# A change to a kernel

A Trainium2 kernel in raw Bass. Each change is traced through the code before it is run; then its result is given, and at the end why.

## The inputs

From the reference program:

~~~python
D_MODEL = 1024
BATCH = 1
SEQ = 512
DEPTH = 2
GRID_W = 64
CTX_LEN = 256
N_MIXERS = 2
RMS_EPS = 1e-6
RW_HEAD = 64
RW_WIDTH = D_MODEL
RW_HEADS = RW_WIDTH // RW_HEAD
W_LORA = 64
A_LORA = 64
RW_IN_COLS = 4 * RW_WIDTH + 2 * (W_LORA + A_LORA)
RW_MIX_COLS = 3 * RW_WIDTH + 2 * (W_LORA + A_LORA)
GN_EPS = 64e-5
DA_HEADS = 8
DA_HEAD = 64
DA_VHEAD = 2 * DA_HEAD
DA_QW = DA_HEADS * 2 * DA_HEAD
DA_VW = DA_HEADS * DA_VHEAD
DA_GW = DA_VW
DA_IN_COLS = 2 * DA_QW + DA_VW + DA_GW
SUBLN_EPS = 1e-5
ROPE_THETA = 10000.0
ROPE_FREQS = DA_HEAD // 4
Q_BLOCK = 128
N_A = (DEPTH + 1) // 2
N_B = DEPTH // 2
EPS = 1e-6
N_MOD = 9
GROUP_W = 256
MIX_W = 4 * GROUP_W
FNET_HEADS = 4
FNET_HD = GROUP_W // FNET_HEADS
MLA_HEADS = 4
QK_NOPE = 64
QK_ROPE = 32
AXIS_ROPE = QK_ROPE // 2
V_HD = 64
Q_RANK = 192
KV_RANK = 128
ROPE_BASE = 10000.0
SGU_HEADS = 4
SGU_HD = GROUP_W // SGU_HEADS
SGU_CHUNK = 128
POOL_WINDOWS = (2, 4, 8, 16)
POOL_GROUPS = len(POOL_WINDOWS)
D_FF = 2816
OFF_F = 0
def setup_inputs(seed=0):
    out = dict(first_inputs(seed))
    for name, value in second_inputs(seed + 1).items():
        if name != "x":
            out[name + "_2"] = value
    return out
def setup_inputs(seed=0):
    import zlib
    import numpy as np
    out = dict(_drawn_inputs(seed))
    spreads = {}
    factors = {'norm_g': 6.042,
     'rw_w2': 44.588,
     'rw_a0': 7.036,
     'rw_a2': 7.198,
     'rw_gn_g': 64.0,
     'rw_gn_b': 64.0,
     'da_qn': 42.377,
     'da_kn': 49.826,
     'da_lam': 8.0,
     'da_subln': 177.336,
     'ctx_2': 64.0,
     'c_ctx_2': 20.191,
     'g_ffn1_2': 21.368,
     'g_q_2': 200.0,
     'w_uq_2': 10.314,
     'g_kv_2': 200.0,
     'g_sgu_2': 29.208,
     'b_sgu_2': 200.0,
     's_pool_2': 22.52,
     'g_ffn2_2': 22.216,
     'rw_kk': 6.877,
     'b_ada_2': 8.0,
     'w13_ffn1_2': 4.157,
     'w2_ffn1_2': 4.194,
     'g_mix_2': 6.58,
     'w_in_2': 2.972,
     'w_fnet_2': 23.799,
     'w_ukv_2': 3.398,
     'w_sgu_2': 8.0,
     'w_pool_2': 8.0,
     'w_out_2': 2.939,
     'w13_ffn2_2': 4.161,
     'w2_ffn2_2': 4.17}
    for name, (base, spread) in spreads.items():
        noise = np.random.default_rng([zlib.crc32(name.encode()), seed]).standard_normal(out[name].shape)
        drawn = base * np.exp(spread * noise) if base else spread * noise
        out[name] = jnp.asarray(drawn.astype(out[name].dtype))
    for name, factor in factors.items():
        out[name] = (out[name] * factor).astype(out[name].dtype)
    return out
~~~

## The kernel

This version passes the check below. Parts that the changes do not touch are left out, as marked.

~~~python
import math
from contextlib import ExitStack
import concourse.bass as bass
import numpy as np
from concourse import mybir
from concourse.alu_op_type import AluOpType as ALU
F32 = mybir.dt.float32
F32R = mybir.dt.float32r
ACT = mybir.ActivationFunctionType
AX = mybir.AxisListType.X
P = 128
D = 1024
KT = D // P
LAT = 512
CTX = 256
T = LAT + CTX
NB = T // P
CH = 64
NCH = T // CH
HD = 64
PAIRS = 8
D_FF = 2816
DA_HEADS = 8
FT = D_FF // P
# ... lines 25 to 29 left out
PSUM_BANK = 512
# ... lines 31 to 37 left out
    row, col = np.arange(P)[:, None], np.arange(P)[None, :]
# ... lines 39 to 41 left out
    def rotation(n, half, start=0):
# ... lines 43 to 55 left out
    row, col = np.arange(P)[:, None] % CH, np.arange(CH)[None, :]
# ... lines 57 to 87 left out
    cs = [np.block([[m, z], [z, m]]) for m in (np.cos(ang), np.sin(ang))]
    t["dft_head"] = np.concatenate(cs, 1).astype(np.float32)
    for name, L in (("dft_lat", LAT), ("dft_ctx", CTX)):
# ... lines 91 to 97 left out
        for c0, L in BOTH:
# ... lines 99 to 104 left out
    out, at = {}, 0
# ... lines 106 to 120 left out
(MU_R, MU_K, MU_V, W0_F, W0_B, A0_F, A0_B, KKW, KAW, RKW, GNG, GNB) = range(12)
# ... lines 122 to 144 left out
SHARED = {
# ... lines 146 to 152 left out
    "g_hi_ready0": "ada_row_done0",
# ... lines 154 to 160 stand in the diff
    "qk_rstd_broadcast": "pair_w_ready",
# ... lines 162 to 181 left out
    "pair_w_ready_v": "mix_table1_ready",
# ... lines 183 to 188 stand in the diff
    "w_sums_made": "t_ready",
    "products_copied": "x_ready",
    "products_added": "u_copied",
# ... lines 192 to 196 left out
    def at(self, i, k):
        return self.per * i + (self.base + k)
class Chain:
    def __init__(self, eng, own, i=0, before=()):
        self.eng, self.own, self.i, self.count = eng, own, i, dict(before)
    def mark(self, ins, sig=None):
        sig = sig or self.own
# ... lines 204 to 206 left out
    def __call__(self, ins, sig=None):
        sig = self.mark(ins, sig)
        self.eng.wait_ge(sig.h, sig.at(self.i, self.count[sig]))
    def end(self, before={}):
        for sig, n in self.count.items():
# ... lines 212 to 215 left out
        self.K, self.C, self.at, self.buf = K, C, at, [b[:, 0:C] for b in buf]
        sig = K.sig
        self.sq_ready, self.acc_ready, self.sum_done = sig("squares_ready"), sig("squares_added"), sig("norm_sum_done")
        self.std_ready, self.rec_ready, self.rstd_done = sig("norm_std_ready"), sig("norm_rstd_ready"), sig("norm_rstd_broadcast")
# ... lines 220 to 238 left out
        mm, PS, at = self.K.nc.tensor.matmul, self.K.PS, self.at
# ... lines 240 to 251 left out
class Kernel:
    def __init__(self, nc, stack, dram):
        self.nc, self.stack, self.dram = nc, stack, dram
# ... lines 255 to 259 left out
        self.phase_at, _ = offsets(phase_tables())
# ... lines 261 to 265 left out
        self.PS = stack.enter_context(nc.psum_tensor("banks", [P, 8 * PSUM_BANK], F32))
        self.landing, = self.place("all", [("landing", 4096, F32, 44672)])
        self.land = [self.landing[:, 2048 * s:2048 * s + 2048] for s in range(2)]
    def sb(self, scope, name, n, dt=F32):
        return scope.enter_context(self.nc.sbuf_tensor(name, [P, n], dt))
# ... lines 271 to 281 left out
        self.HN = self.sb(scope, f"x_normed_{tag}", KT * T)
# ... lines 283 to 286 left out
    def overlay(self, tag, sizes):
        return [self.nc.alloc_sbuf_tensor_at(f"{name}_{tag}", [P, n], F32R, offset=self.mixer_at + 4 * at)[:, :] for name, n, at in sizes]
# ... lines 289 to 291 left out
        for _ in range(n):
            self.nc.tensor.matmul(self.PS[:, b * 512:b * 512 + 256], self.const("ident"), self.consts[:, 0:256], start=True, stop=True)
    def sig(self, name, per=1):
        s = self.signals[name]
        s.per = per
        return s
    def advance(self, turns, *sigs):
        for s in sigs:
            s.base += s.per * turns
# ... lines 301 to 304 left out
        at, n = self.const_at[name]
        return self.consts[:, at:at + n]
    def par(self, name):
        at, n = PARAM_AT[name]
        return self.params[:, at:at + n]
    def x3(self, t):
        return t[:, :].rearrange("p (k n) -> p k n", n=T)
    def carve(self, region, sizes):
        out, at = [], 0
# ... lines 314 to 318 left out
    def opening(self):
        nc, PS = self.nc, self.PS
        X, HN = self.x3(self.X), self.x3(self.HN)
        TILES = 4
# ... lines 323 to 325 left out
        W_pair = self.ring[:, 0:4096].rearrange("p (k n) -> p k n", n=512)
        U, _ = self.carve(self.rwkv_arena()[9], [3 * 772, 772])
# ... lines 328 to 336 left out
        bank = lambda b, n=512: PS[:, b * 512:b * 512 + n]
        row_bank, turn_bank, rstd_bank = bank(6, P), bank(7, P), 4
        mm, tt = nc.tensor.matmul, nc.vector.tensor_tensor
        sig = self.sig
        consts_loaded, params_loaded, x_loaded = sig("consts_loaded", 16), sig("params_loaded", 16), sig("x_loaded", 32)
        wkv_loaded, lw_ready = sig("wkv_consts_loaded", 16), sig("lora_in_ready", 16)
        pair_w = [sig(n, 16) for n in ("pair_w_ready", "pair_w_ready_r", "pair_w_ready_v", "pair_w_ready_g")]
        w_ready = [sig(f"first_w_ready{n}", 16) for n in range(TILES)]
        silu_ready, zeroed = sig("silu_ready"), sig("silu_zeroed")
        rows_done, rows_copied, turned, added = sig("ada_row_done0", 4), sig("ada_row_copied0"), sig("ada_transposed0"), sig("ada_tile_out0")
        sq_ready, acc_ready = sig("squares_ready"), sig("squares_added")
# ... lines 348 to 354 stand in the diff
            def _(sp):
                sp.dma_start(self.consts[:, :], self.dram["consts"]).then_inc(consts_loaded.h, 16)
                sp.dma_start(self.params[:, :], self.dram["params"]).then_inc(params_loaded.h, 16)
                sp.dma_start(X[:, :, 0:LAT], self.dram["x_t"]).then_inc(x_loaded.h, 16)
                sp.dma_start(X[:, :, LAT:T], self.dram["ctx_t"]).then_inc(x_loaded.h, 16)
# ... lines 360 to 375 left out
        with nc.Block() as block:
# ... lines 377 to 386 left out
            def _(pe):
# ... lines 388 to 414 left out
                pe.wait_ge(lw_ready.h, lw_ready.at(0, 16))
                for k in range(KT):
                    pe.wait_ge((hn_a, hn_v)[k % 2].h, (hn_a, hn_v)[k % 2].at(k // 2, 1))
# ... lines 418 to 424 stand in the diff
                act.wait_ge(consts_loaded.h, consts_loaded.at(0, 16))
# ... lines 426 to 436 left out
                nc.scalar.activation(std[:, 0:NB], bank(rstd_bank, NB), ACT.Sqrt, bias=eps, scale=1.0 / D).then_inc(std_ready.h, 1)
                for n in range(TILES):
                    take_rows(n)
                act.wait_ge(gain_ready.h, gain_ready.at(0, 1))
                for k in range(0, KT, 2):
                    act.wait_ge(hat_ready.h, hat_ready.at(0, k + 1))
# ... lines 443 to 449 stand in the diff
            def _(dve):
                L = Chain(dve, own)
# ... lines 452 to 464 left out
                for k in range(KT):
                    tt(HN[:, k], X[:, k], bank(rstd_bank, T), ALU.mult).then_inc(hat_ready.h, 1)
                for n in range(TILES):
                    add_bias(n)
                L(nc.vector.scalar_tensor_tensor(A, scale, 1.0, gain.unsqueeze(2).broadcast_to([P, KT, 2]), ALU.add, ALU.mult), gain_ready)
                dve.wait_ge(hat_ready.h, hat_ready.at(0, KT))
                for k in range(1, KT, 2):
# ... lines 472 to 487 stand in the diff
        n_hn, n_ring, n_y = KT * T, 2 * FT * 256, KT * T
        YHt, YLt, WHt, WLt = self.overlay(name, [
            ("y_hi", n_hn, 0), ("y_lo", n_y, n_hn + n_ring + n_y), ("o_w_hi", 4096, n_hn + n_ring + 2 * n_y), ("o_w_lo", 4096, n_hn + n_ring + 2 * n_y + 4096)])
        YH, YL = (t[:, 0:KT * C].rearrange("p (k n) -> p k n", n=C) for t in (YHt, YLt))
        WH, WL = (t.rearrange("p (s k n) -> p s k n", s=2, n=256) for t in (WHt, WLt))
        land = [self.land[g % 2].rearrange("p (k n) -> p k n", n=256) for g in range(G)]
# ... lines 494 to 496 left out
        sig, mm = self.sig, nc.tensor.matmul
        w_ready, own = [sig("w_ready0", 16), sig("w_ready1", 16)], sig("dve_order")
        w_hi, w_lo, y_hi, y_lo = sig("w_hi_ready0"), sig("w_lo_ready0"), sig("x_hi_ready"), sig("x_lo_ready")
        tile_done, tile_out = sig("tile_done0"), sig("group_out0")
        bank = lambda m, c0, n: PS[:, 2 * (m % 4) * 512 + c0:2 * (m % 4) * 512 + c0 + n]
# ... lines 502 to 601 left out
        nc, PS, X = self.nc, self.PS, self.x3(self.X)
# ... lines 603 to 619 left out
        for kind, u in units:
# ... lines 621 to 632 left out
        for kind, u in units:
# ... lines 634 to 646 left out
        splits_at, nxt = [], RING
# ... lines 648 to 656 left out
            ("w_hi", RING * 512, F32R), ("w_lo", RING * 512, F32R), ("ffn_tiles", 3 * 384 + 2 * T, F32),
# ... lines 658 to 661 left out
        land = self.land
# ... lines 663 to 672 left out
        half = self.small[:, 32:48].rearrange("p (k c) -> p k c", c=2)
        tt, stt, mm = nc.vector.tensor_tensor, nc.vector.scalar_tensor_tensor, nc.tensor.matmul
        bank = lambda b, n=H: PS[:, b * 512:b * 512 + n]
        spans = [(0, C)] if C <= 512 else [(0, H), (H, H)]
        sig = self.sig
        gain_ready, half_ready, own = sig("norm_gain_ready"), sig("half_gate_ready"), sig("dve_order")
        hat_ready, full_ready, hi_ready, lo_ready = sig("normed_ready"), sig("norm_out_ready"), sig("x_hi_ready"), sig("x_lo_ready")
        sums_made, sums_hi, sums_lo = sig("x_sums_made"), sig("x_sums_hi"), sig("x_sums_lo")
        w_ready = [sig(f"w_ready{s}", 16) for s in range(2)]
        whi, wlo, wsum, slot_done, out_done = sig("w_hi_ready0"), sig("w_lo_ready0"), sig("w_sums_made"), sig("tile_done0"), sig("group_out0")
# ... lines 683 to 685 left out
        for kind, u in units:
# ... lines 687 to 1000 left out
    def final(self, gain):
        nc, PS, X = self.nc, self.PS, self.x3(self.X)
# ... lines 1003 to 1017 left out
    def shift(self, L, U, tmp, out, mu):
        nc = self.nc
        L(nc.vector.tensor_tensor(tmp[:, 0:770], U[:, 0:770], U[:, 2:772], ALU.add))
# ... lines 1021 to 1032 stand in the diff
        levels = self.const("levels").rearrange("p (l n) -> p l n", n=2 * CH)
# ... lines 1034 to 1040 stand in the diff
        Kt, Rt, kb, bb = KR[:, 0], KR[:, 1], two(a[7]), two(a[8])
        rest, W_, W2, spare = a[9], *self.carve(self.ring, [4096, 256, 6912])
        Wp = W_.rearrange("p (k n) -> p k n", n=512)
        U, past_u = self.carve(self.X, [3 * 772, 3828])
        U = U.rearrange("p (j n) -> p j n", n=772)
        tmp, r, k, kkn, aD, E2, sq = self.carve(rest, [772, T, T, T, 2 * T, 2 * NCH * 65, T])
# ... lines 1047 to 1051 left out
        with_own, without = (E2[:, 0, :, 1:65], E2[:, 1, :, 0:64]), (E2[:, 0, :, 0:64], E2[:, 1, :, 1:65])
# ... lines 1053 to 1066 left out
        more = self.small[:, 64:64 + 56].rearrange("p (i n) -> p i n", n=7)
        pair = self.par("pair").rearrange("p (i n) -> p i n", n=12)
        bank = lambda b, n=512: PS[:, b * 512:b * 512 + n]
        banks2 = lambda b: PS[:, b * 512:b * 512 + 1024].rearrange("p (h n) -> p h n", n=512)
        half = lambda x: slice(HD * x, HD * x + HD)
# ... lines 1072 to 1074 left out
        sig = self.sig
        w_ready, lw_ready, pads, more_ready = [sig(n, 16) for n in ("pair_w_ready", "pair_w_ready_r", "pair_w_ready_v", "pair_w_ready_g")], sig("lora_w_ready", 16), sig("pads_zeroed"), sig("pair_params_ready")
        proj_done, u_copied, gate_ready = sig("proj_done", 4), sig("u_copied", 3), sig("gate_silu_ready")
        lora_done, rates_ready, fac_ready = sig("lora_done", 4), sig("rates_ready", 4), sig("rate_gains_ready", 2)
        ls_ready, exp_ready = sig("log_decay_ready", 2), sig("exps_ready", 4)
# ... lines 1080 to 1089 left out
        hat_done, hat_ready = sig("hat_done", 4), sig("hat_ready", 4)
# ... lines 1091 to 1093 left out
        o_done, o_copied, rt_ready, mk_summed = sig("o_done", 16), sig("o_copied", 2), sig("rt_ready", 2), sig("mk_summed", 2)
        scan_done, state_ready = sig("scan_done", 44), sig("state_ready", 22)
        oscan_done, o_ready, osum_done = sig("o_scan_done", 2), sig("o_ready"), sig("o_sum_done")
        o_centred, osq_ready, ovar_done, ostd_ready = sig("o_centred"), sig("o_square_ready"), sig("o_var_done"), sig("o_std_ready")
        orec_ready, obc_done, o_scaled = sig("o_rstd_ready"), sig("o_rstd_broadcast", 2), sig("o_scaled")
        pair_done = sig("pair_done")
        shifted_in, tanh_ready = sig("lora_shifted"), sig("lora_tanh_ready")
# ... lines 1101 to 1106 stand in the diff
        rows = spare[:, 0:2 * P].rearrange("p (s n) -> p s n", n=P)
# ... lines 1108 to 1111 left out
        own = sig("dve_order")
        mm, tt, stt = nc.tensor.matmul, nc.vector.tensor_tensor, nc.vector.scalar_tensor_tensor
        steps = [(s, d) for s in range(1, NCH) for d in range(2)]
        K_, R_, V_, G_ = range(4)
        columns_of = {K_: 1, R_: 0, V_: 2, G_: 3}
        proj_bank = {K_: 6, R_: 4, V_: 6, G_: 4}
        lora_bank = lambda i, q: (2, 4, 2 if i else 0, 4 if i else 2)[q]
        with nc.Block() as block:
            @block.sync
            def _(sp):
                for i in range(PAIRS):
                    for j in range(4 if i else 0):
                        c = columns_of[j] * P
                        sp.wait_ge(proj_done.h, proj_done.at(i - 1, j + 1))
                        sp.dma_start(Wp[:, :, c:c + P], self.dram["rw_pair"][i][:, :, c:c + P]).then_inc(w_ready[j].h, 16)
# ... lines 1127 to 1133 stand in the diff
                    if n == 1:
                        sp.wait_ge(o_done.h, o_done.at(PAIRS - 1, 16))
# ... lines 1136 to 1139 left out
                    if n == 4:
# ... lines 1141 to 1146 stand in the diff
                for pad in (U[:, :, 0:1], U[:, :, LAT + 1:LAT + 3], U[:, :, T + 3:T + 4]):
# ... lines 1148 to 1159 left out
            @block.tensor
# ... lines 1161 to 1174 stand in the diff
                        ins = mm(PS[:, b * 512 + c0:b * 512 + c0 + n], W2[HD * d:HD * d + HD, w * P:w * P + P],
                                 LW[HD * d:HD * d + HD, w, c0:c0 + n], start=True, stop=True)
                        if c0:
                            ins.then_inc(lora_done.h, 1)
                        yield n / 597
                def head_sum(b, src, done):
                    for c0, n in BOTH:
                        ins = mm(PS[:, b * 512 + c0:b * 512 + c0 + n], blk, src[:, c0:c0 + n], start=True, stop=True)
                        if c0:
                            ins.then_inc(done.h, 1)
                        yield n / 597
# ... lines 1186 to 1198 left out
                def beside_scan(i, nxt, gn):
# ... lines 1200 to 1216 left out
                    if i is not None:
                        pe.wait_ge(rates_ready.h, rates_ready.at(nxt, 1))
                    yield from lora(nxt, 2)
                    pe.wait_ge(rates_ready.h, rates_ready.at(nxt, 1 if i is None else 2))
                    yield from lora(nxt, 3)
# ... lines 1222 to 1228 stand in the diff
                        yield next(receptance)
                    if gn is not None:
                        pe.wait_ge(osq_ready.h, osq_ready.at(gn, 1))
                        pe.wait_ge(o_centred.h, o_centred.at(gn, 1))
# ... lines 1233 to 1268 left out
                def beside_last_scan(i):
                    yield from outputs(i)
# ... lines 1271 to 1277 stand in the diff
                    yield from head_stats(2, sq, ovar_done)
                    pe.wait_ge(o_centred.h, o_centred.at(i - 1, 1))
# ... lines 1280 to 1286 left out
                def first_products(i, e, j):
                    for q in range(4):
                        d, src, ba, col = q % 2, (kb, bb)[q // 2], 4 * e + 2 * (q // 2), 128 * (q % 2)
# ... lines 1290 to 1434 left out
                def scan_of(i, fill):
                    pe.wait_ge(block_ready.h, block_ready.at(i, 1))
                    owed = -sum(next(fill) for _ in range(3))
                    pe.wait_ge(block_ready.h, block_ready.at(i, 2))
                    for n, (s, d) in enumerate(steps):
                        if n >= 2:
                            pe.wait_ge(state_ready.h, state_ready.at(i, n - 1))
                        to, before = ORDER[d][s], ORDER[d][s - 1]
# ... lines 1443 to 1450 stand in the diff
                        ds_ = [d for d in range(2) if ORDER[d][0] != c]
# ... lines 1452 to 1459 left out
                        pass
# ... lines 1461 to 1467 stand in the diff
                    for _ in head_stats(2, sq, ovar_done):
# ... lines 1469 to 1481 left out
            def _(act):
# ... lines 1483 to 1487 left out
                def take_columns(n):
                    act.wait_ge(turned.h, turned.at(n, 1))
                    nc.scalar.copy(mods[:, 4 * n:4 * n + 4], bank(7, P).rearrange("p (j c) -> p j c", c=32)[:, :, 0:2]).then_inc(cols_taken.h, 1)
                def take_projection(i, j):
                    act.wait_ge(proj_done.h, proj_done.at(i, j + 1))
# ... lines 1493 to 1501 stand in the diff
                def streams_of(i, gn):
                    for q in range(4):
                        if q == (0 if i == 0 else 2):
                            take_projection(i, K_)
# ... lines 1506 to 1511 stand in the diff
                    for d in range(2):
                        act.wait_ge(ls_ready.h, ls_ready.at(i, d + 1))
# ... lines 1514 to 1518 left out
                        deviations(gn)
# ... lines 1520 to 1525 stand in the diff
                    act.wait_ge(proj_done.h, proj_done.at(i, 4))
                    if gn is not None:
                        act.wait_ge(pair_done.h, pair_done.at(gn, 1))
                    nc.scalar.activation(Gs[i % 2], bank(4, T), ACT.Silu).then_inc(gate_ready.h, 1)
                def blocks_of(i):
# ... lines 1531 to 1537 left out
                    for l in range(5):
# ... lines 1539 to 1541 left out
                        for e in range(2):
                            if l <= 2:
# ... lines 1544 to 1546 left out
                                nc.scalar.copy(Vt[e][:, l].rearrange("p h n -> p (h n)"), bank(4 * e + 2)[:, 2 * P:3 * P]).then_inc(tm_ready.h, 1)
                            if l == 3:
# ... lines 1549 to 1554 stand in the diff
                        act.wait_ge(xz_done.h, xz_done.at(i, 32 + 4 * e + 4))
                        nc.scalar.copy(dst[:, :, 0:2].rearrange("p b x h n -> p b (x h n)"), src[:, :, 0:2 * P])
                        nc.scalar.mul(dst[:, :, 2:4].rearrange("p b x h n -> p b (x h n)"), src[:, :, 2 * P:4 * P], -1.0).then_inc(hat_ready.h, 1)
                    for e in range(2):
                        take_hats(e, 0, 2, 4 * e + 2, e + 1)
                    for e in range(2):
                        act.wait_ge(y_done.h, y_done.at(i, 2 * e + 2))
                        nc.scalar.copy(GK[e][:, 0:2].rearrange("p b d h x n -> p (b d h x n)"), bank(4 * e, 1024)).then_inc(y_ready.h, 1)
# ... lines 1563 to 1569 stand in the diff
                act.wait_ge(shifted_in.h, shifted_in.at(0, 1))
                nc.scalar.activation(LW[:, 0, :], LW[:, 0, :], ACT.Tanh).then_inc(tanh_ready.h, 1)
# ... lines 1572 to 1591 left out
            def _(dve):
# ... lines 1593 to 1601 left out
                def shifted(i, j, dst, ready, L):
                    dve.wait_ge(u_copied.h, u_copied.at(i, j + 1))
                    b, keep = proj_bank[j] * 512, more[:, i, j:j + 1]
# ... lines 1605 to 1624 stand in the diff
                        Rc = Rt[:, :, 3 * e * P:3 * (e + 1) * P].rearrange("p d (b c n) -> p c b d n", c=2, n=CH)[:, c]
                        L.mark(tt(Rc, Rc, banks2(4)[:, c, 0:384].rearrange("p (b d n) -> p b d n", b=3, d=2), ALU.add),
                               rt_ready if c else None)
                def beside_scan(nxt, gn, L):
# ... lines 1629 to 1636 left out
                    dve.wait_ge(rates_ready.h, rates_ready.at(nxt, 1))
                    L.mark(nc.vector.tensor_tensor_scan(Ls[:, 0], reset, sw[:, 0], 0.0, ALU.mult, ALU.add), ls_ready)
                    yield 9
                    dve.wait_ge(rates_ready.h, rates_ready.at(nxt, 2))
                    L(nc.vector.tensor_tensor_scan(Ls[:, 1, ::-1], reset, sw[:, 1, ::-1], 0.0, ALU.mult, ALU.add), ls_ready)
# ... lines 1642 to 1647 stand in the diff
                    dve.wait_ge(fac_ready.h, fac_ready.at(nxt, 2))
# ... lines 1649 to 1656 left out
                    if gn is not None:
# ... lines 1658 to 1663 stand in the diff
                    yield 28
# ... lines 1665 to 1708 left out
                def blocks_of(i, L):
# ... lines 1710 to 1719 left out
                    for l in range(5):
                        for e in range(2):
# ... lines 1722 to 1727 stand in the diff
                            L.mark(tt(X_, X_, banks2(4 * e)[:, :, 0:384].rearrange("p h (x n) -> p h x n", n=CH), ALU.subtract), x_ready)
# ... lines 1729 to 1738 left out
                def scan_of(i, fill, L):
                    due = next(fill)
                    for n, (s, d) in enumerate(steps):
                        dve.wait_ge(scan_done.h, scan_done.at(i, 2 * n + 2))
                        c, b = ORDER[d][s] % 2, ORDER[d][s] // 2
                        L.mark(stt(Nall[:, c, b, d], bank(d)[:, 0:CH], EPc[i % 2][:, c, b, d:d + 1], Nall[:, c, b, d], ALU.mult, ALU.add), state_ready)
                        while due <= n:
# ... lines 1746 to 1752 stand in the diff
                        pass
                L = Chain(dve, own)
# ... lines 1755 to 1770 left out
                self.advance(L.count[own], own)
# ... lines 1772 to 1778 stand in the diff
                     y2_ready, mn_done, block_ready, o_done, o_copied, rt_ready, mk_summed, scan_done, state_ready, oscan_done, o_ready,
                     osum_done, o_centred, osq_ready, ovar_done, ostd_ready, orec_ready, obc_done, o_scaled, pair_done)
    def diff_attention(self, gain, shift, scale_by):
        nc, PS = self.nc, self.PS
        HN = self.x3(self.HN)
# ... lines 1784 to 1787 left out
        QT, HEADS, QK_N = LAT // P, DA_HEADS, LAT + T
        Yf, rope, QKf, raw, sq, VGf, Pf, attn, AT, O, On, junk, lams, ada_w, rows = self.carve(
            self.arena, [8 * LAT, 2 * LAT, 2 * QK_N, QK_N, QK_N, 2 * 1280, 4 * T, 2 * T, 2 * T, LAT, LAT, P, 392, 4096, 2 * P])
        Y = Yf.rearrange("p (k n) -> p k n", n=LAT)
# ... lines 1792 to 1794 left out
        raw, sq = part(raw), part(sq)
# ... lines 1796 to 1800 left out
        AT = AT.rearrange("p (s t n) -> p s t n", s=2, n=P)
# ... lines 1802 to 1808 left out
        bank = lambda b, n=512: PS[:, b * 512:b * 512 + n]
# ... lines 1810 to 1815 left out
        half = lambda c: slice(HD * c, HD * c + HD)
        mm, tt, stt = nc.tensor.matmul, nc.vector.tensor_tensor, nc.vector.scalar_tensor_tensor
        sig = self.sig
        gain_ready, hat_ready, hn_ready = sig("da_gain_ready"), sig("da_hat_ready"), sig("da_normed_ready")
        lam_loaded, lam_sums, lam_exps, lam_row, lam_bc = sig("lam_loaded", 32), sig("lam_sums"), sig("lam_exps"), sig("lam_row"), sig("lam_broadcast")
        lam_ready = sig("lam_ready")
        w_ready = [sig(f"da_w_ready{s}", 16) for s in range(2)]
        k_done, q_done, vg_done = sig("k_projected"), sig("q_projected"), sig("vg_projected", NB)
        k_copied, q_copied, vg_copied, gate_ready = sig("k_taken"), sig("q_taken"), sig("vg_taken", NB), sig("da_gate_ready")
        stat_done, std_ready, rec_ready, bc_done = sig("qk_sums_done"), sig("qk_std_ready"), sig("qk_rstd_ready"), sig("qk_rstd_broadcast", 4)
        qk_normed, rot_done, roped = sig("qk_normed", 2), sig("qk_rotated", 2), sig("qk_roped", 2)
        s_done, max_ready, p_ready, attn_ready = sig("scores_done", 2 * QT), sig("max_ready", QT), sig("probs_ready", 2 * QT), sig("attn_ready", QT)
        pt_done, at_ready, pv_done, pv_taken = sig("attn_transposed", QT), sig("attn_t_ready", QT), sig("pv_done", QT), sig("pv_taken", QT)
# ... lines 1829 to 1833 left out
        own = sig("dve_order")
        X, A, rstd = self.x3(self.X), small[:, 52:68].rearrange("p (k c) -> p k c", c=2), bank(2, T)
        at, n_rope = self.phase_at["rope_da"]
# ... lines 1837 to 2231 left out
        self.HH, self.HL, self.arena, self.ring, self.WH, self.WL, self.WH2, self.WL2, self.late, self.ZH, self.ZL = self.place(tag, [
            ("n_hi", KT * T, F32R, x), ("n_lo", KT * T, F32R, x + KT * T), ("arena", arena_n, F32, arena), ("weight_ring", held, F32, ring),
            ("w_hi", 2 * KT * P, F32R, w), ("w_lo", 2 * KT * P, F32R, w + 2 * KT * P),
            ("w_third_hi", KT * P, F32R, keys_at), ("w_third_lo", KT * P, F32R, keys_at + KT * P),
            ("late", 10080, F32, x), ("z_hi", KT * T, F32R, x), ("z_lo", KT * T, F32R, x + KT * T)])
# ... lines 2237 to 2259 left out
    def mixing(self, layer, last, gain, shift, scale, gate, following):
# ... lines 2261 to 2264 left out
        X, HH, HL = self.x3(self.X), self.x3(self.HH), self.x3(self.HL)
# ... lines 2266 to 2272 left out
        N_IN, N_OUT, IN_TILES = 6, 4, 11
# ... lines 2274 to 2299 left out
        G = G.rearrange("p (t j n) -> p t j n", j=2, n=P)
# ... lines 2301 to 2477 left out
                def head(i):
                    b = 2 * (i % 3)
                    if i >= 3:
                        pe.wait_ge(head_out.h, head_out.at(0, i - 2))
                    if i < 4:
                        for c0, n in segs:
                            mm(PS[0:96, b * 512 + c0:b * 512 + c0 + n], uq[:, 0, 96 * i:96 * i + 96], Z[:, 2, c0:c0 + n], start=True, stop=False)
                            ins = mm(PS[0:96, b * 512 + c0:b * 512 + c0 + n], uq[0:64, 1, 96 * i:96 * i + 96], Z[0:64, 3, c0:c0 + n], start=False, stop=True)
                    else:
                        for c0, n in BOTH:
                            ins = mm(PS[0:64, b * 512 + c0:b * 512 + c0 + n], ukv[:, half(i - 4)], Z[:, 4, c0:c0 + n], start=True, stop=True)
                    ins.then_inc(head_done.h, 1)
# ... lines 2490 to 2823 left out
def build(nc, dram):
    with ExitStack() as stack:
        K = Kernel(nc, stack, dram)
# ... lines 2827 to 2832 stand in the diff
            K.rwkv()
            Y = K.arena[:, 0:KT * T].rearrange("p (k n) -> p k n", n=T)
# ... lines 2835 to 2838 left out
            Y = K.arena[:, 0:KT * LAT].rearrange("p (k n) -> p k n", n=LAT)
# ... lines 2840 to 2928 left out
def kernel(**inputs):
    import concourse.bacc as bacc
    from concourse.bass_utils import run_bass_kernel_spmd
# ... lines 2932 to 2937 stand in the diff
    got = r.results[0]["out_t"].reshape(P, KT, LAT)
    return np.ascontiguousarray(got.transpose(2, 1, 0)).reshape(1, LAT, D)
~~~

## The check

Each version is built for the chip and then run in the instruction-level simulator with its race detector on. The run must end, and the outputs must be finite and agree with the reference within bounds. A version can fail by a data race, a semaphore race, a deadlock, NaN or inf, wrong values, a read of memory that it has not written, or a refusal by the build. The simulator fills memory that was never written with NaN and refuses most reads of bytes that still belong to an earlier tile. The race detector takes semaphore waits and drains, with what follows from them, as order. Queue order serves between TensorE's matmuls and transposes, except in the row-tile case below; on another engine it does not order a compute instruction's write after an earlier compute instruction's read, whatever the distance. It also counts as data races, when nothing orders them, two engines on one PSUM bank and 32-partition quadrant, reads included; two matmuls from different row tiles of one tiling mode into one bank and quadrant; and two Pool instructions in which different Q7 cores both read or both write the same 16 partitions, the cores being counted from each operand's start partition. A wait on an engine's compute instruction covers its earlier compute instructions. Most reads of SBUF or PSUM bytes last written under another tensor's name are refused, padding included.

## Change 1, to the kernel above

~~~diff
--- before.py
+++ after.py
@@ -154,7 +154,6 @@
     "g_lo_ready": "ada_tile_out0",
     "group_out0": "ada_transposed0",
     "half_gate_ready": "am_done",
-    "lora_in_done": "pv_done",
     "lora_in_ready": "qk_normed",
     "odd_normed_ready": "qk_std_ready",
     "params_loaded": "qk_sums_done",
@@ -183,6 +182,13 @@
     "pair_w_ready_g": "mix_table2_ready",
     "mk_copied": "lam_sums",
     "mk_masked": "lam_row",
+    "rw_w_hi": "kv_copied",
+    "rw_w_lo": "latents_copied",
+    "rw_x_hi": "gelu_ready",
+    "rw_x_lo": "pooled",
+    "lora_tile_read": "gate_normed",
+    "y_stashed": "mla_out",
+    "y_back": "max_ready",
     "x_sums_made": "streams_ready",
     "x_sums_hi": "state_ready",
     "x_sums_lo": "scan_done",
@@ -348,7 +354,10 @@
         sum_done, std_ready, rec_ready, rstd_done = sig("norm_sum_done"), sig("norm_std_ready"), sig("norm_rstd_ready"), sig("norm_rstd_broadcast")
         hat_ready, gain_ready = sig("normed_ready"), sig("norm_gain_ready")
         hn_a, hn_v = sig("even_normed_ready"), sig("odd_normed_ready")
-        lora_done, own = sig("lora_in_done"), sig("dve_order")
+        own = sig("dve_order")
+        XH, XL, WH, WL = self.rw_split
+        x_hi, x_lo, lora_read = sig("rw_x_hi"), sig("rw_x_lo"), sig("lora_tile_read")
+        w_hi, w_lo, of_keys = sig("rw_w_hi", 4), sig("rw_w_lo", 4), (slice(P, 2 * P), slice(0, P))
         quarter = lambda x: [self.signals[n].h for n in SIGNALS[x::4]]
         with nc.Block() as block:
             @block.sync
@@ -418,7 +427,7 @@
                     for j in range(2):
                         for c, (c0, n) in enumerate(BOTH):
                             ins = mm(bank(2 * j + c, n), W_lora[:, k, j * P:j * P + P], HN[:, k, c0:c0 + n], start=k == 0, stop=k == KT - 1)
-                ins.then_inc(lora_done.h, 1)
+                    ins.then_inc(lora_read.h, 1)
             @block.scalar
             def _(act):
                 act.wait_ge(params_loaded.h, params_loaded.at(0, 16))
@@ -443,7 +452,13 @@
                     for c, (c0, n) in enumerate(BOTH):
                         ins = nc.scalar.activation(HN[:, k, c0:c0 + n], HN[:, k, c0:c0 + n], ACT.Identity, bias=shift[:, k, c:c + 1], scale=A[:, k, c:c + 1])
                     ins.then_inc(hn_a.h, 1)
-                act.wait_ge(lora_done.h, lora_done.at(0, 1))
+                for k in range(KT):
+                    act.wait_ge((hn_a, hn_v)[k % 2].h, (hn_a, hn_v)[k % 2].at(k // 2, 1))
+                    nc.scalar.copy(XH[k], HN[:, k]).then_inc(x_hi.h, 1)
+                for j in range(2):
+                    act.wait_ge(pair_w[j].h, pair_w[j].at(0, 16))
+                    nc.scalar.copy(WH[j], W_pair[:, :, of_keys[j]]).then_inc(w_hi.h, 1)
+                act.wait_ge(lora_read.h, lora_read.at(0, KT))
                 nc.scalar.copy(U[:, 1, 1:1 + LAT], bank(2))
                 nc.scalar.copy(U[:, 1, LAT + 3:T + 3], bank(3, CTX))
             @block.vector
@@ -472,16 +487,22 @@
                     for c, (c0, n) in enumerate(BOTH):
                         ins = nc.vector.tensor_scalar(HN[:, k, c0:c0 + n], HN[:, k, c0:c0 + n], A[:, k, c:c + 1], shift[:, k, c:c + 1], ALU.mult, ALU.add)
                     ins.then_inc(hn_v.h, 1)
-                dve.wait_ge(lora_done.h, lora_done.at(0, 1))
+                for j in range(2):
+                    dve.wait_ge(w_hi.h, w_hi.at(0, j + 1))
+                    tt(WL[:, :, of_keys[j]], W_pair[:, :, of_keys[j]], WH[j].bitcast(F32), ALU.subtract).then_inc(w_lo.h, 1)
+                for k in range(KT):
+                    dve.wait_ge(x_hi.h, x_hi.at(0, k + 1))
+                    dve.wait_ge(lora_read.h, lora_read.at(0, k + 1))
+                    tt(XL[:, k], HN[:, k], XH[k].bitcast(F32), ALU.subtract).then_inc(x_lo.h, 1)
                 nc.vector.tensor_copy(U[:, 0, 1:1 + LAT], bank(0))
                 L(nc.vector.tensor_copy(U[:, 0, LAT + 3:T + 3], bank(1, CTX)))
                 self.advance(L.count[own], own)
         self.advance(1, consts_loaded, params_loaded, x_loaded, wkv_loaded, lw_ready, *w_ready, silu_ready, zeroed,
-                     sum_done, std_ready, rec_ready, rstd_done, gain_ready, lora_done)
+                     sum_done, std_ready, rec_ready, rstd_done, gain_ready)
         self.advance(TILES, rows_done, rows_copied, turned, added)
         self.advance(KT // 2, hn_a, hn_v)
         self.advance(KT - 1, acc_ready)
-        self.advance(KT, hat_ready, sq_ready)
+        self.advance(KT, hat_ready, sq_ready, x_hi, x_lo, lora_read)
     def linear(self, name, x, segs, gate, C_norm, norm_at, also):
         nc, PS, X = self.nc, self.PS, self.x3(self.X)
         C, G = segs[-1][0] + segs[-1][1], 4
@@ -1021,12 +1042,18 @@
         L(nc.vector.scalar_tensor_tensor(tmp[:, 0:770], tmp[:, 0:770], 0.5, U[:, 1:771], ALU.mult, ALU.subtract))
         L(nc.vector.scalar_tensor_tensor(out[:, 0:LAT], tmp[:, 0:LAT], mu, U[:, 1:1 + LAT], ALU.mult, ALU.add))
         L(nc.vector.scalar_tensor_tensor(out[:, LAT:T], tmp[:, LAT + 2:T + 2], mu, U[:, LAT + 3:T + 3], ALU.mult, ALU.add))
+    def rwkv_split(self):
+        y, land = KT * T + 2 * FT * 256, 44672
+        some, more, lo, h0, h1, wlo = self.overlay("rwkv", [
+            ("rw_x_hi", 6 * T, y), ("rw_x_hi2", 2 * T, land), ("rw_x_lo", KT * T, 0), ("rw_w_hi0", KT * P, land + 2 * T),
+            ("rw_w_hi1", KT * P, land + 2 * T + KT * P), ("rw_w_lo", 4096, KT * T)])
+        hi = [(some if k < 6 else more)[:, T * (k % 6):T * (k % 6) + T] for k in range(KT)]
+        return hi, self.x3(lo), [h.rearrange("p (k n) -> p k n", n=P) for h in (h0, h1)], wlo.rearrange("p (k n) -> p k n", n=512)
     def rwkv_arena(self):
         a = self.carve(self.arena, [KT * T, 2 * T, T, T, T, T, 4 * T, 2 * T, 2 * T, 7552, T])
         return a
     def rwkv(self):
         nc, PS = self.nc, self.PS
-        HN = self.x3(self.HN)
         blk, ident = self.const("head_ones"), self.const("ident")
         eps, reset, eye = self.const("eps"), self.const("chunk_reset"), self.const("eye")
         mask_kb, mask_bb = self.const("mask_kb"), self.const("mask_bb").rearrange("p (x n) -> p x n", n=CH)
@@ -1034,7 +1061,10 @@
         two = lambda ap: ap.rearrange("p (d n) -> p d n", d=2)
         chunks = lambda ap: ap.rearrange("p (c n) -> p c n", n=CH)
         a = self.rwkv_arena()
-        Y = a[0].rearrange("p (k n) -> p k n", n=T)
+        home = a[0].rearrange("p (k n) -> p k n", n=T)
+        Y = [home[:, k if k > 5 else 6 + k % 2] for k in range(PAIRS)]
+        stash = self.dram["y_stash"].rearrange("p (k n) -> p k n", n=T)
+        XH, XL, WH, WL = self.rw_split
         LW = a[1].rearrange("p (j n) -> p j n", n=T)
         Gs, v, bon = (a[2], a[5]), a[3], (a[4], a[10])
         KR = a[6].rearrange("p (w d n) -> p w d n", w=2, n=T)
@@ -1101,6 +1131,7 @@
         ada_ready = [sig(f"ada_w_ready{s}", 16) for s in range(2)]
         rows_done, rows_copied, turned, cols_taken = sig("ada_row_done0", 4), sig("ada_row_copied0"), sig("ada_transposed0"), sig("ada_columns_taken")
         ada_added, back = sig("ada_tile_out0"), sig("residual_loaded", 32)
+        w_hi, w_lo, y_stashed, y_back = sig("rw_w_hi", 4), sig("rw_w_lo", 4), sig("y_stashed", 16), sig("y_back", 16)
         ADA = 8
         ada_w = [t.rearrange("p (k n) -> p k n", n=512) for t in (W_, rest[:, 0:4096])]
         sil = self.small[:, 128:128 + 32 * KT].rearrange("p (k n) -> p k n", n=32)
@@ -1127,7 +1158,12 @@
                     if i:
                         sp.wait_ge(lora_done.h, lora_done.at(i, 0))
                     sp.dma_start(W2, self.dram["rw_lora2"][i]).then_inc(lw_ready.h, 16)
+                    if i > 1:
+                        sp.wait_ge(pair_done.h, pair_done.at(i - 2, 1))
+                        sp.dma_start(stash[:, i - 2], Y[i - 2]).then_inc(y_stashed.h, 16)
                 sp.wait_ge(proj_done.h, proj_done.at(PAIRS, 0))
+                sp.wait_ge(y_stashed.h, y_stashed.at(5, 16))
+                sp.dma_start(home[:, 0:6], stash).then_inc(y_back.h, 16)
                 for n in range(2):
                     self.prefetch(sp, n, self.dram["rw_out"][n].rearrange("p k n -> p (k n)"))
                 for n in range(ADA):
@@ -1141,6 +1177,7 @@
                         sp.dma_start(X3[:, :, 0:LAT], self.dram["x_t"]).then_inc(back.h, 16)
                         sp.dma_start(X3[:, :, LAT:T], self.dram["ctx_t"]).then_inc(back.h, 16)
                 sp.wait_ge(back.h, back.at(0, 32))
+                sp.wait_ge(y_back.h, y_back.at(0, 16))
             @block.gpsimd
             def _(pool):
                 zero = lambda n: eps[:, 4:5].unsqueeze(2).broadcast_to([P, 3, n])
@@ -1161,14 +1198,17 @@
             def _(pe):
                 def project(i, j):
                     b, col = proj_bank[j], columns_of[j]
-                    pe.wait_ge(w_ready[j].h, w_ready[j].at(i, 16))
+                    pe.wait_ge(w_lo.h, w_lo.at(i, j + 1))
                     for c0, n in BOTH:
+                        o = PS[:, b * 512 + c0:b * 512 + c0 + n]
                         for kt in range(KT):
-                            ins = mm(PS[:, b * 512 + c0:b * 512 + c0 + n], Wp[:, kt, col * P:col * P + P], HN[:, kt, c0:c0 + n],
-                                     start=kt == 0, stop=kt == KT - 1)
+                            wh, wl, xh, xl = WH[j % 2][:, kt], WL[:, kt, col * P:col * P + P], XH[kt][:, c0:c0 + n], XL[:, kt, c0:c0 + n]
+                            mm(o, wh, xh, start=kt == 0, stop=False)
+                            mm(o, wh, xl, start=False, stop=False)
+                            ins = mm(o, wl, xh, start=False, stop=kt == KT - 1)
                             if (c0, kt) == (LAT, KT - 1):
                                 ins.then_inc(proj_done.h, 1)
-                            yield n / 597
+                            yield n / 740
                 def lora(i, q):
                     d, w, b = q % 2, q // 2, lora_bank(i, q)
                     for c0, n in BOTH:
@@ -1222,7 +1262,7 @@
                     pe.wait_ge(rates_ready.h, rates_ready.at(nxt, 2 if i is None else 3))
                     if gn is not None:
                         pe.wait_ge(o_ready.h, o_ready.at(gn, 1))
-                        yield from head_sum(2, Y[:, gn], osum_done)
+                        yield from head_sum(2, Y[gn], osum_done)
                     pe.wait_ge(rates_ready.h, rates_ready.at(nxt, 4))
                     receptance = project(nxt, R_)
                     for _ in range(KT):
@@ -1271,7 +1311,7 @@
                     pe.wait_ge(o_copied.h, o_copied.at(i, 2))
                     pe.wait_ge(rt_ready.h, rt_ready.at(i, 2))
                     pe.wait_ge(o_ready.h, o_ready.at(i - 1, 1))
-                    yield from head_sum(2, Y[:, i - 1], osum_done)
+                    yield from head_sum(2, Y[i - 1], osum_done)
                     yield from tile_rows(0)
                     yield from tile_turn(0)
                     pe.wait_ge(osq_ready.h, osq_ready.at(i - 1, 1))
@@ -1443,8 +1483,8 @@
                         for h in range(2):
                             mm(bank(d)[half(h), 0:CH], Mst[half(h), to % 2, to // 2, d], Nall[half(h), before % 2, before // 2, d],
                                start=True, stop=True).then_inc(scan_done.h, 1)
-                        owed += 1.55 if i + 1 < PAIRS else 0.8
-                        while owed > 0:
+                        owed += 1.3 if i + 1 < PAIRS else 0.8
+                        while d and owed > 0:
                             owed -= next(fill, 3)
                     pe.wait_ge(state_ready.h, state_ready.at(i, 22))
                     for c in range(NCH):
@@ -1461,7 +1501,7 @@
                 def last_norm(gn):
                     tile = lambda n: (*tile_rows(n), *tile_turn(n))
                     pe.wait_ge(o_ready.h, o_ready.at(gn, 1))
-                    for _ in head_sum(2, Y[:, gn], osum_done):
+                    for _ in head_sum(2, Y[gn], osum_done):
                         pass
                     tile(5)
                     pe.wait_ge(osq_ready.h, osq_ready.at(gn, 1))
@@ -1493,9 +1533,12 @@
                     b, half_mu = proj_bank[j] * 512, more[:, i, 3 + j:4 + j]
                     nc.scalar.activation(U[:, j, 1:1 + LAT], PS[:, b:b + LAT], ACT.Copy, scale=half_mu)
                     nc.scalar.activation(U[:, j, LAT + 3:T + 3], PS[:, b + LAT:b + T], ACT.Copy, scale=half_mu).then_inc(u_copied.h, 1)
+                def head(i, j):
+                    act.wait_ge(w_ready[j].h, w_ready[j].at(i, 16))
+                    nc.scalar.copy(WH[j % 2], Wp[:, :, columns_of[j] * P:columns_of[j] * P + P]).then_inc(w_hi.h, 1)
                 def centred_squares(gn):
                     act.wait_ge(o_centred.h, o_centred.at(gn, 1))
-                    nc.scalar.activation(sq, Y[:, gn], ACT.Square).then_inc(osq_ready.h, 1)
+                    nc.scalar.activation(sq, Y[gn], ACT.Square).then_inc(osq_ready.h, 1)
                 def deviations(gn):
                     act.wait_ge(ovar_done.h, ovar_done.at(gn, 1))
                     nc.scalar.activation(ostd, bank(2, 12), ACT.Sqrt, bias=eps[:, 2:3], scale=1.0 / HD).then_inc(ostd_ready.h, 1)
@@ -1506,6 +1549,7 @@
                         act.wait_ge(lora_done.h, lora_done.at(i, q + 1))
                         dst = (sw if q < 2 else aD)[:, q % 2]
                         nc.scalar.activation(dst, bank(lora_bank(i, q), T), ACT.Sigmoid, bias=pair[:, i, W0_F + q:W0_F + q + 1]).then_inc(rates_ready.h, 1)
+                    head(i, V_)
                     act.wait_ge(rates_ready.h, rates_ready.at(i, 4))
                     for d in range(2):
                         nc.scalar.activation(fac[:, d], aD[:, d], ACT.Identity, bias=more[:, i, 6:7], scale=pair[:, i, KAW:KAW + 1]).then_inc(fac_ready.h, 1)
@@ -1520,6 +1564,7 @@
                     act.wait_ge(k_ready.h, k_ready.at(i, 1))
                     nc.scalar.activation(sq, k, ACT.Square, scale=pair[:, i, KKW:KKW + 1]).then_inc(ksq_ready.h, 1)
                     take_projection(i, R_)
+                    head(i, G_)
                     act.wait_ge(kss_done.h, kss_done.at(i, 1))
                     nc.scalar.activation(kstd, bank(6, 12), ACT.Sqrt, bias=eps[:, 3:4]).then_inc(kstd_ready.h, 1)
                     take_projection(i, V_)
@@ -1549,6 +1594,8 @@
                                 act.wait_ge(g_done.h, g_done.at(i, 2 * e + 2))
                                 nc.scalar.copy(GK[e][:, :, :, :, 0].rearrange("p b d h n -> p (b d h) n"),
                                                bank(4 * e + 2, 768).rearrange("p (x n) -> p x n", n=HD)).then_inc(g_ready.h, 1)
+                        if i + 1 < PAIRS and l in (1, 2):
+                            head(i + 1, (K_, R_)[l - 1])
                     def take_hats(e, b, n, bnk, m):
                         src, dst = banks2(bnk) if n == 2 else bank(bnk).unsqueeze(1), kbb[e][:, b:b + n]
                         act.wait_ge(hat_done.h, hat_done.at(i, m))
@@ -1563,7 +1610,9 @@
                         take_hats(e, 2, 1, 4 * e + 3, 2 + e + 1)
                     for e in range(2):
                         act.wait_ge(o_done.h, o_done.at(i, 8 * e + 4))
-                        nc.scalar.copy(Y[:, i, 3 * e * P:3 * (e + 1) * P].rearrange("p (b c n) -> p c b n", c=2, n=CH),
+                        if 2 <= i < 6:
+                            act.wait_ge(y_stashed.h, y_stashed.at(i - 2, 16))
+                        nc.scalar.copy(Y[i][:, 3 * e * P:3 * (e + 1) * P].rearrange("p (b c n) -> p c b n", c=2, n=CH),
                                        banks2(2)[:, :, 0:192].rearrange("p c (b n) -> p c b n", n=CH)).then_inc(o_copied.h, 1)
                 act.wait_ge(pads.h, pads.at(0, 1))
                 act.wait_ge(more_ready.h, more_ready.at(0, 1))
@@ -1605,20 +1654,26 @@
                     L(tt(tmp[:, 0:770], U[:, j, 0:770], U[:, j, 2:772], ALU.add))
                     L.mark(stt(dst[:, 0:LAT], PS[:, b:b + LAT], keep, tmp[:, 0:LAT], ALU.mult, ALU.add))
                     L(stt(dst[:, LAT:T], PS[:, b + LAT:b + T], keep, tmp[:, LAT + 2:T + 2], ALU.mult, ALU.add), ready)
+                def remainder(i, j, half, L):
+                    dve.wait_ge(w_hi.h, w_hi.at(i, j + 1))
+                    ks, cs = slice(4 * half, 4 * half + 4), slice(columns_of[j] * P, columns_of[j] * P + P)
+                    ins = tt(WL[:, ks, cs], Wp[:, ks, cs], WH[j % 2][:, ks].bitcast(F32), ALU.subtract)
+                    if half:
+                        ins.then_inc(w_lo.h, 1)
                 def centre(gn, L):
                     dve.wait_ge(osum_done.h, osum_done.at(gn, 1))
-                    L(stt(Y[:, gn], bank(2, T), -1.0 / HD, Y[:, gn], ALU.mult, ALU.add), o_centred)
+                    L(stt(Y[gn], bank(2, T), -1.0 / HD, Y[gn], ALU.mult, ALU.add), o_centred)
                 def rstd(gn, L):
                     dve.wait_ge(ostd_ready.h, ostd_ready.at(gn, 1))
                     L(nc.vector.reciprocal(orec, ostd), orec_ready)
                 def normalise(gn, L):
                     dve.wait_ge(obc_done.h, obc_done.at(gn, 2))
                     dve.wait_ge(osq_ready.h, osq_ready.at(gn, 1))
-                    L(stt(Y[:, gn], Y[:, gn], pair[:, gn, GNG:GNG + 1], bank(2, T), ALU.mult, ALU.mult), o_scaled)
+                    L(stt(Y[gn], Y[gn], pair[:, gn, GNG:GNG + 1], bank(2, T), ALU.mult, ALU.mult), o_scaled)
                 def gated(gn, L):
-                    L(stt(Y[:, gn], Y[:, gn], pair[:, gn, GNB:GNB + 1], bon[gn % 2], ALU.add, ALU.add))
+                    L(stt(Y[gn], Y[gn], pair[:, gn, GNB:GNB + 1], bon[gn % 2], ALU.add, ALU.add))
                     dve.wait_ge(gate_ready.h, gate_ready.at(gn, 1))
-                    L(tt(Y[:, gn], Y[:, gn], Gs[gn % 2], ALU.mult), pair_done)
+                    L(tt(Y[gn], Y[gn], Gs[gn % 2], ALU.mult), pair_done)
                 def receptance_terms(i, e, L):
                     dve.wait_ge(o_done.h, o_done.at(i, 8 * e + 8))
                     for c in range(2):
@@ -1642,6 +1697,9 @@
                     yield 12
                     shifted(nxt, K_, k, k_ready, L)
                     yield 14
+                    for half in range(2):
+                        remainder(nxt, V_, half, L)
+                    yield 15
                     if gn is not None:
                         centre(gn, L)
                     yield 16
@@ -1658,6 +1716,8 @@
                         rstd(gn, L)
                     yield 21
                     shifted(nxt, R_, r, r_ready, L)
+                    for half in range(2):
+                        remainder(nxt, G_, half, L)
                     yield 22
                     L(tt(bp, fac[:, 0], fac[:, 1], ALU.add))
                     L(stt(bp, bp, pair[:, nxt, RKW:RKW + 1], r, ALU.mult, ALU.mult), bsq_ready)
@@ -1722,6 +1782,8 @@
                             dve.wait_ge(z_done.h, z_done.at(i, 4 * (2 * l + e) + 4))
                             L.mark(tt(Zs[e].rearrange("p c b d n -> p c b (d n)"), banks2(4 * e)[:, :, 0:384].rearrange("p c (b n) -> p c b n", b=3),
                                       levels[:, l].unsqueeze(1).unsqueeze(1).broadcast_to([P, 2, 3, 2 * CH]), ALU.mult), z_masked)
+                            if i + 1 < PAIRS and (l, e) in ((2, 0), (3, 0), (4, 0), (4, 1)):
+                                remainder(i + 1, (K_, R_)[l // 4], (l - 2) % 2 if l < 4 else e, L)
                         for e in range(2):
                             dve.wait_ge(xz_done.h, xz_done.at(i, 4 * (2 * l + e) + 4))
                             X_ = XR[e].rearrange("p b d w h n -> p h (b d) w n")[:, :, :, 0]
@@ -1746,7 +1808,7 @@
                             due = next(fill, 99)
                     dve.wait_ge(o_copied.h, o_copied.at(i, 2))
                     dve.wait_ge(oscan_done.h, oscan_done.at(i, 2))
-                    L(tt(Y[:, i], Y[:, i], bank(0, T), ALU.add), o_ready)
+                    L(tt(Y[i], Y[i], bank(0, T), ALU.add), o_ready)
                     if i + 1 < PAIRS:
                         receptances(i + 1, L)
                     for _ in fill:
@@ -1772,7 +1834,9 @@
         self.advance(1, pads, more_ready, shifted_in, tanh_ready, ada_added, back)
         self.advance(ADA // 2, *ada_ready)
         self.advance(ADA, rows_done, rows_copied, turned, cols_taken)
-        self.advance(PAIRS, *w_ready, lw_ready, proj_done, u_copied, gate_ready, lora_done, rates_ready, fac_ready, ls_ready,
+        self.advance(1, y_back)
+        self.advance(6, y_stashed)
+        self.advance(PAIRS, w_hi, w_lo, *w_ready, lw_ready, proj_done, u_copied, gate_ready, lora_done, rates_ready, fac_ready, ls_ready,
                      exp_ready, k_ready, r_ready, v_ready, ksq_ready, kss_done, kstd_ready, krec_ready, kbc_done, kkn_ready,
                      bsq_ready, bsum_done, streams, bon_ready, am_done, am_masked, mk_copied, mk_masked, as_done, as_ready, x_ready, z_done, z_masked, xz_done,
                      t_done, t_ready, tr_done, tm_ready, hat_done, hat_ready, g_done, g_ready, y_done, y_ready, y2_done,
@@ -2827,6 +2891,7 @@
         mods = K.mods[:, :].rearrange("p (t c) -> p t c", c=2)
         with ExitStack() as scope:
             K.mixer_buffers(scope, "first", wkv=True)
+            K.rw_split = K.rwkv_split()
             K.opening()
             m = lambda layer, j: mods[:, 24 * layer + 8 * j:24 * layer + 8 * j + 8, :]
             ng = lambda layer: K.par("norm_g")[:, 8 * layer:8 * layer + 8]
@@ -2932,6 +2997,7 @@
     arrays = packed(inputs)
     nc = bacc.Bacc("TRN2", target_bir_lowering=False, num_devices=1, dynamic_dma_scratch_size=1024)
     dram = {n: nc.dram_tensor(f"in_{n}", v.shape, F32, kind="ExternalInput").ap() for n, v in arrays.items()}
+    dram["y_stash"] = nc.dram_tensor("y_stash", (P, 6 * T), F32, kind="Internal").ap()
     dram["out"] = nc.dram_tensor("out_t", (P, KT, LAT), F32, kind="ExternalOutput").ap()
     build(nc, dram)
     r = run_bass_kernel_spmd(nc, [{f"in_{n}": v for n, v in arrays.items()}], core_ids=[0])
~~~

### Trace

Step 1. The hunks in order.
- `SHARED`: `lora_in_done` goes; seven names gain partners, among them `y_stashed` and `y_back`.
- Opening signals: `rw_split` views, `x_hi`, `x_lo`, `lora_read`, `w_hi` and `w_lo` with 4 per turn.
- Opening PE: one `lora_read` increment per k.
- Opening ACT and DVE: XH copies, WH copies for keys 0 and 1, WL and XL remainders.
- `rwkv_split`: six overlays, on HN, ring, arena and landing bytes.
- `rwkv`: Y becomes a list over `home` slots; `stash` in DRAM; XH, XL, WH, WL.
- SP: stash DMAs for i = 2..7, `y_back` reload, three waits.
- PE `project`: three matmuls per kt; scan pacing 1.3 and `while d and`.
- ACT: `head`, a `y_stashed` guard before the Y copy. DVE: `remainder`, Y indexing.
- Advances, `build`, `kernel`: bookkeeping and the `y_stash` tensor.

Step 2. Overlays. `y` = 6144 + 11264 = 17408. `rw_x_hi` covers 4608 words there, six slots of T = 768. `linear` puts `y_lo` after `n_hn + n_ring + n_y`, consistent with HN at 0, ring at 6144 and arena at 17408; the placing lines are left out. On that reading XL lies on HN, WL on ring words 0..4095, and XH[0..5] on `home` slots 0..5. Landing takes 1536 + 1024 + 1024 = 3584 of 4096 words. What the opening's first weights occupy is left out.

Step 3. Does XL overwrite HN too early? `tt(XL[:, k], HN[:, k], XH[k]...)` waits for `x_hi.at(0, k + 1)`, so the ACT read is done, and for `lora_read.at(0, k + 1)`, so the LoRA matmuls of tile k are done. For k = 0 that is 1 and 1, for k = 7 it is 8 and 8. `rwkv` drops its HN view, so no printed read there uses the old name.

Step 4. Nothing waits on `x_lo`; `project(0, K_)` waits only for `w_lo`, incremented before XL is made. The two lie in separate `nc.Block()`s. The opening's ACT copies into U[:, 1] also carry no increment and are consumed in `rwkv`, so the kernel leans on the block boundary for order. The boundary's code is not shown; this stays a small doubt, not a finding.

Step 5. Weight signals. Pair 0 gets K and R in the opening, V and G in `streams_of` and `beside_scan`. Pairs 1..7 get K and R in `blocks_of(i - 1)` (`l in (1, 2)`), then V and G. That is 32 increments on each, equal to `advance(PAIRS, ...)` at 4 per turn, and the order K, R, V, G matches `at(i, j + 1)`.

Step 6. WH has two buffers for four keys. `head(i, V_)` overwrites WH[0] after `take_projection(i, K_)` has waited for `proj_done.at(i, 1)`; `head(i, G_)` follows `take_projection(i, R_)`. `head(i + 1, K_)` follows the V projection and `head(i + 1, R_)` the `proj_done.at(i, 4)` wait. Each reuse is closed; the DVE reads are covered because PE waited for `w_lo` before projecting.

Step 7. Wp and WL share bytes. The DMA for (i, j) waits for `proj_done.at(i - 1, j + 1)`, after all WL reads and, through `w_lo`, after both remainder halves. `head` then reads Wp under the DMA's name before `remainder` rewrites it. Closed.

Step 8. Can the scan pacing deadlock? A projection is 8 × 768 / 740 = 8.3 units, or 6.4 steps at 1.3. V comes after K, four LoRA products and R; its remainder is made once DVE passes the 14 mark. G comes after V, and its remainder is due at 21, inside the 22 steps. No cycle appears, though part of the filler is left out.

Step 9. SP order. At iteration i, SP waits for `pair_done.at(i - 2, 1)`, made during scan i - 1, whose weights SP has already issued in the same iteration. Weights for i + 1 are wanted in `blocks_of(i)`, later. No cycle. Stashes: i = 2..7 gives 0..5, six, matching `advance(6, y_stashed)` and the final `at(5, 16)` = 96 above base.

Step 10. Y slots. `home[:, k if k > 5 else 6 + k % 2]` gives k = 0, 2, 4 → slot 6; 1, 3, 5 → slot 7; 6 → slot 6; 7 → slot 7. So Y[6] reuses the bytes of Y[4], and Y[7] those of Y[5].

Step 11. The guard is `if 2 <= i < 6: act.wait_ge(y_stashed.h, y_stashed.at(i - 2, 16))`. At i = 2 ACT waits for stash 0 (16) before writing slot 6; at i = 5 for stash 3 (64) before slot 7. At i = 6 the condition is false: ACT copies into Y[6] = slot 6 while `sp.dma_start(stash[:, 4], Y[4])`, issued at SP iteration 6 after `pair_done.at(4, 1)`, may still be reading that slot. At i = 7 the same holds for stash 5 and slot 7.

Step 12. Does another wait close it? `y_stashed` is otherwise awaited only by SP at the end, after `proj_done.at(PAIRS, 0)`. The ACT copy waits for `o_done.at(6, ...)`, a PE signal. `pair_done(4)` precedes the stash and says nothing of its completion.

Step 13. One indirect path remains. `head(7, K_)` in `blocks_of(6)` waits for `w_ready[0].at(7, 16)`, whose DMA SP issued after stash 4. The Trainium skill's DMA page says a semaphore write lands after earlier writes of the same SDMA engine, yet that completion is not FIFO per issuing engine and that one DMA's completion semaphore is the order an author has. A later DMA's semaphore is therefore not a wait on stash 4. For i = 7 even this path is missing, since `i + 1 < PAIRS` is false and no `head` runs in `blocks_of(7)`. The receptance loads of pair 7 were issued before stash 5, as the j loop precedes the stash in iteration 7. Nothing orders stash 5's read of slot 7 before the Y[7] write.

Step 14. The reload. `home[:, 0:6]` is written after all projections (XH no longer read) and after `y_stashed.at(5, 16)`; SP's closing `y_back` wait and the block end cover its readers. The landing prefetch also follows the last projection. Both close.

Step 15. Operands. WH, WL, XH and XL are F32R, written by ACT or DVE; the subtract bitcasts to F32 and its operands are in SBUF. Nothing illegal shows.

Step 16. Ranking. The missing stash wait at i = 6 and, with no indirect path at all, at i = 7 is an unordered write after a DMA read, present on every schedule for a detector that counts only waits and drains. The hidden placings and the block boundary are lesser doubts. The forecast is a data race on `home` slots 6 and 7.

Verdict before the run: it fails with a data race (chance of passing: 14 in 100).

### Result

The version failed with a data race.

~~~text
RaceCondition: Single-core race (core 0)
WRITE(arena_first) without proper synchronization with prior op READ(arena_first) that updates mla_out to 97, but this WRITE only waited on mla_out >= 81. The prior op is SDMA packets on HWDGE queue of SP (qSPDynamicHW) engines 0,1,2,3,4,5,6,7,8,9,10,11,12,13,14,15 (#55 on engine 0).
Prior Instruction I-712 :  SP DMACopy wait:S[pair_done]>=7 out=[dt.float32@y_stash_set+3840:[[4608, 128], [1, 768]]] in=[dt.float32@arena_first_set+5376:[[25216, 128], [1, 768]]] queue=qSPDynamicHW mode=Copy oob_is_err=True cce_op=AluOpType.bypass single_packet=False ant_dge_precooked=True  update:S[mla_out]+=16
Current Instruction I-14401 : ACT TensorCopy wait:S[o_done]>=117 out=[dt.float32@arena_first_set+5376:[[25216, 128], [64, 2], [128, 3], [1, 64]]] in=[dt.float32@banks_set+1024:[[4096, 128], [512, 2], [1, 192]]]  update:S[o_copied]++1
~~~

## Trying a fix

Steps 11 and 13 found it for i = 7: arena offset 5376 is slot 7, stash offset 3840 is stash 5, raising `mla_out` from 81 to 97; `o_done` >= 117 is pair 7's first Y copy. The bound `i < 6` drops that wait; i = 6 needs its own too.

~~~diff
--- before.py
+++ after.py
@@ -1611,5 +1611,5 @@
                     for e in range(2):
                         act.wait_ge(o_done.h, o_done.at(i, 8 * e + 4))
-                        if 2 <= i < 6:
+                        if i > 1:
                             act.wait_ge(y_stashed.h, y_stashed.at(i - 2, 16))
                         nc.scalar.copy(Y[i][:, 3 * e * P:3 * (e + 1) * P].rearrange("p (b c n) -> p c b n", c=2, n=CH),
~~~

Pairs 6 and 7 now wait for 80 and 96 above the base, the completions of stashes 4 and 5, before reusing slots 6 and 7. SP issues stash 5 in iteration 7 after `pair_done` of pair 5, made during scan 6, so blocks of pair 7 should not deadlock. No count or byte changes. The remaining risk is a fault further on, in the reload, the block boundary or the split's values; passing is more likely. Chance of passing: 80 in 100.

The patched version passed the check.

The run confirms that the wider guard ends the race; the patched version was not run on a chip. The patch cures the fault and gives up no part of the change. "i = 6 needs its own too" is false for the detector: at pair 7's copy the message credits ACT with 81, the fifth stash's full count, and pair 6's copy, which comes earlier in ACT's order, is not the one reported. That wait is a safeguard. The forecast's "during scan 6" rests partly on left-out lines.

## Why change 1 failed

The deciding rule: a write over bytes that a DMA reads must be ordered after that read, for example by a wait, direct or through other engines, on the DMA's own full count or on the full count of a later DMA that uses all of its rings. Within one ring a later packet's write comes after an earlier packet's read. The message shows the rule at work, and the Trainium skill's DMA page makes the full count the sign that data has landed.

Before the change `Y[:, i]` gave each pair its own slot and nothing was stashed, so no such wait was needed.

The hazard is real on a chip too, since no wait keeps ACT at pair 7 from overwriting bytes still being stashed; how often it would was not measured.

The trace in hindsight. Steps 10 to 13 decided it, and pair 7 is the reported pair. Steps 11, 13 and 16 are wrong about pair 6. Step 13's "not a wait on stash 4" is false: the message's credit of 81 is 5 × 16 + 1, likely gained through `w_ready[0].at(7, 16)` in `head(7, K_)`. Step 13 took completion that is not FIFO per issuing engine to leave the stash's read unordered. If both DMAs use all 16 engines, as 128-partition shapes suggest, the weight load's full count covers stash 4's read on every ring. So "may still be reading that slot" (step 11) and "at i = 6" as a fault (step 16) fall. Steps 2, 4, 8 and 14 leaned on left-out lines; whether XL is safe across the block boundary is not settled by the failure, though the patched version passed the check.

To carry over. When a change makes later turns reuse slots that a DMA is still saving, follow the reuse to its last turn, and for each turn name the wait that covers that DMA's read. It may be a full-count wait on a later DMA that runs on all of the same SDMA engines and the same queue.
